# A change to a kernel

A Trainium2 kernel in Tile. Each change is traced through the code before it is run; then its result is given, and at the end why.

## The inputs

From the reference program:

~~~python
D_MODEL = 1024
BATCH = 1
SEQ = 256
DEPTH = 1
MEM_LEN = 256
CHUNK = 64
ML_HEADS = 4
ML_DV = D_MODEL // ML_HEADS
ML_DQK = ML_DV // 2
ML_QK_W = ML_HEADS * ML_DQK
ML_V_W = ML_HEADS * ML_DV
GDN_DK = 128
GDN_DV = 128
GDN_QK_HEADS = D_MODEL // GDN_DK
GDN_V_HEADS = 2 * GDN_QK_HEADS
GDN_QK_W = GDN_QK_HEADS * GDN_DK
GDN_V_W = GDN_V_HEADS * GDN_DV
GDN_CONV_CH = 2 * GDN_QK_W + GDN_V_W
CONV_K = 4
XA_HEADS = 4
XA_DH = D_MODEL // XA_HEADS
N_EXPERTS = 32
TOP_K = 4
D_EXPERT = D_MODEL
SWIGLU_LIMIT = 7.0
SWIGLU_ALPHA = 1.702
MOE_BLOCK = 256
DN_ALPHA = (2 * DEPTH) ** 0.25
DN_BETA = (8 * DEPTH) ** -0.25
LN_EPS = 1e-5
RMS_EPS = 1e-6
IN_SPLITS = (ML_QK_W, ML_QK_W, ML_V_W, ML_V_W, 2 * ML_HEADS,
             GDN_CONV_CH, GDN_V_W, GDN_V_HEADS, GDN_V_HEADS, D_MODEL, D_MODEL)
IN_W = sum(IN_SPLITS)
kernel_name = 'hybrid_mlstm_gdn_xattn_moe_deepnorm'
~~~

The reference program's inputs, by name, type and shape:

~~~text
x: float32 [1, 256, 1024]
mem: float32 [1, 256, 1024]
ln_in_g: float32 [1024]
ln_in_b: float32 [1024]
w_in: float32 [1, 1024, 11304]
ml_gate_bias: float32 [1, 8]
ml_norm_g: float32 [1, 1024]
gdn_conv_w: float32 [1, 4, 4096]
gdn_a_log: float32 [1, 16]
gdn_dt_bias: float32 [1, 16]
gdn_norm_g: float32 [1, 128]
w_branch_ml: float32 [1, 1024, 1024]
w_branch_gdn: float32 [1, 2048, 1024]
w_mix_out: float32 [1, 1024, 1024]
ln1_g: float32 [1, 1024]
ln1_b: float32 [1, 1024]
xa_wq: float32 [1, 1024, 1024]
xa_wk: float32 [1, 1024, 1024]
xa_wv: float32 [1, 1024, 1024]
xa_wo: float32 [1, 1024, 1024]
ln2_g: float32 [1, 1024]
ln2_b: float32 [1, 1024]
w_router: float32 [1, 1024, 32]
b_router: float32 [1, 32]
w_gu: float32 [1, 32, 1024, 2048]
b_gu: float32 [1, 32, 2048]
w_dn: float32 [1, 32, 1024, 1024]
b_dn: float32 [1, 32, 1024]
ln3_g: float32 [1, 1024]
ln3_b: float32 [1, 1024]
~~~

## The kernel

This version passes the check below. Parts that the changes do not touch are left out, as marked.

~~~python
from contextlib import ExitStack
import concourse.bass as bass
import concourse.tile as tile
from concourse import mybir
from concourse._compat import with_exitstack
F32 = mybir.dt.float32
F32R = mybir.dt.float32r
BF16 = mybir.dt.bfloat16
I32 = mybir.dt.int32
U32 = mybir.dt.uint32
AF = mybir.ActivationFunctionType
OP = mybir.AluOpType
AX = mybir.AxisListType
PSUM = bass.MemoryType.PSUM
DRAM = bass.MemoryType.DRAM
S = 256
D = 1024
KT = 8
CH = 64
NCH = S // CH
HQ = 8
# ... lines 22 to 53 left out
        self.first, self.last, self.evac, self.before, self.after = first, last, evac, before, after
        self.ps, self.half_evac = None, None
@with_exitstack
def tile_layer(ctx: ExitStack, tc: tile.TileContext, A, out, stop=None):
# ... lines 58 to 67 left out
    sm = ctx.enter_context(tc.tile_pool(name="small", bufs=2))
# ... lines 69 to 75 left out
    mk_pool = lctx.enter_context(tc.tile_pool(name="mix_small", bufs=1))
    def ps_proj(name):
        return psum.tile([128, 512], F32, name=name, tag="pp", bufs=3)
    def ps_misc(name):
        return psum.tile([128, 512], F32, name=name, tag="pt", bufs=5)
    def a1(shape, dt, name):
        return act1.tile(shape, dt, name=name, tag="a1")
    def a2(shape, dt, name):
        return act2.tile(shape, dt, name=name, tag="a2")
# ... lines 85 to 92 left out
    def load(b, by_cols=False):
        b.raw = wpool.tile([128, KT, 256], F32, name="w_raw", tag="w_raw", bufs=2)
        b.hi, b.lo = [], []
        for c in range(2 if by_cols else 0):
            cs = slice(c * 128, (c + 1) * 128)
# ... lines 98 to 103 left out
    def split_part(b, c):
# ... lines 105 to 110 left out
        nc.scalar.copy(hi, raw)
# ... lines 112 to 114 left out
    def half(b, c, ks=None):
        xh, xl = b.x
        if b.ps is None:
            if b.last and not b.half_evac:
                b.ps = ps_proj("ps_proj").rearrange("p (c t) -> p c t", c=2)
            else:
                b.ps = [ps_proj("ps_proj0")[:, :256], ps_misc("ps_proj1")[:, :256]]
        cs = slice(c * 128, (c + 1) * 128)
        o = b.ps[c] if isinstance(b.ps, list) else b.ps[:, c]
        for k in ks or range(KT):
            st, sp = b.first and k == 0, b.last and k == KT - 1
            if b.tm:
                wh, wl = b.hi[k // 4][:, k % 4], b.lo[k // 4][:, k % 4]
                nc.tensor.matmul(o, xh[:, k, cs], wh, start=st, stop=False, skip_group_check=True)
                nc.tensor.matmul(o, xh[:, k, cs], wl, start=False, stop=False, skip_group_check=True)
                nc.tensor.matmul(o, xl[:, k, cs], wh, start=False, stop=sp, skip_group_check=True)
            else:
                wh, wl = b.hi[c][:, k], b.lo[c][:, k]
                nc.tensor.matmul(o, wh, xh[:, k], start=st, stop=False, skip_group_check=True)
# ... lines 134 to 141 left out
    def drain(g):
        if g in sides:
            for _ in g:
# ... lines 145 to 184 left out
    def evac_now(gen):
        for _ in gen:
            pass
    ident = const.tile([128, 128], F32, name="ident")
    imj = mk_pool.tile([128, 128], F32, name="imj")
# ... lines 190 to 205 left out
    def affine_col(dst, src, g, b, on_act):
        if on_act:
            nc.scalar.activation(dst, src, AF.Identity, bias=b, scale=g)
        else:
            nc.vector.tensor_scalar(dst, src, g, b, op0=OP.mult, op1=OP.add)
    def transpose_split(src, hi, lo, gb=None):
        for kp in range(KT // 2):
            ps = ps_misc("ps_tr").rearrange("p (k t) -> p k t", k=2)
            for t in range(2):
                for k in range(2):
                    nc.tensor.transpose(ps[:, k, t * 128:(t + 1) * 128],
                                        src[:, t, (2 * kp + k) * 128:(2 * kp + k + 1) * 128], ident)
            h = ps
            if gb is not None:
                h = t2([128, 2, S], "hT")
                for k in range(2):
                    c = 2 * kp + k
                    affine_col(h[:, k], ps[:, k], gb[:, c:c + 1], gb[:, 8 + c:9 + c], bool(k))
            nc.scalar.copy(hi[:, 2 * kp:2 * kp + 2], h)
            nc.vector.tensor_sub(lo[:, 2 * kp:2 * kp + 2], h, hi[:, 2 * kp:2 * kp + 2])
            yield
    def gen_affine(gb, g, b, n):
        bcast_row(gb[:, 0], g)
        bcast_row(gb[:, 1], b)
        for _ in range(n):
            yield
        for t in range(2):
            yield
            nc.vector.tensor_mul(hres[:, t], hres[:, t], gb[:, 0])
            yield
            nc.vector.tensor_add(hres[:, t], hres[:, t], gb[:, 1])
    def small_params():
        P = {}
        P["gb_r"] = t2([16, 128], "gb_r")
        for i, nm in enumerate(("ln_in_g", "ln_in_b")):
            nc.gpsimd.dma_start(P["gb_r"][8 * i:8 * i + 8], A[nm].rearrange("(k p) -> k p", p=128))
        rb = P["rb"] = mk_pool.tile([128, 2], F32, name="rb")
        nc.gpsimd.memset(rb, 0.0)
        def col(dst, ap, off, n, step):
            nc.gpsimd.dma_start(dst, bass.AP(tensor=ap.tensor, offset=ap.offset + off, ap=[[step, n], [1, 1]]))
        col(rb[0:4, 0:1], A["ml_gate_bias"], 0, 4, 1)
        col(rb[64:68, 0:1], A["ml_gate_bias"], 4, 4, 1)
        for par in range(2):
            col(rb[96 + 8 * par:104 + 8 * par, 0:1], A["gdn_dt_bias"], par, 8, 2)
            col(rb[96 + 8 * par:104 + 8 * par, 1:2], A["gdn_a_log"], par, 8, 2)
        P["smif"] = mk_pool.tile([128, KT, 8], F32, name="smif")
        P["sgab"] = mk_pool.tile([128, KT, 32], F32, name="sgab")
        nc.gpsimd.dma_start(P["smif"], w_in[:, MIF0:MIF0 + 8].rearrange("(k p) c -> p k c", p=128))
        nc.gpsimd.dma_start(P["sgab"], w_in[:, GA0:GA0 + 32].rearrange("(k p) c -> p k c", p=128))
        P["cw_r"] = t2([128, 128], "cw_r")
        nc.gpsimd.dma_start(P["cw_r"], A["gdn_conv_w"][0].rearrange("j (t c) -> (j t) c", c=128))
        P["ng_r"] = t2([9, 128], "ng_r")
        nc.gpsimd.dma_start(P["ng_r"][0:8], A["ml_norm_g"][0].rearrange("(t c) -> t c", c=128))
        nc.gpsimd.dma_start(P["ng_r"][8:9], A["gdn_norm_g"])
        return P
    P = small_params()
    wsm = a2([128, KT, 128], F32, "wsm")
    wsm_s = a2([128, 2, KT, 128], F32R, "wsm_s")
    wsm_hi, wsm_lo = wsm_s[:, 0], wsm_s[:, 1]
    nc.gpsimd.memset(wsm, 0.0)
    mask128 = mk_pool.tile([128, 128], F32, name="mask128")
    nc.vector.tensor_scalar(mask128, imj, 0.0, NEG, op0=OP.is_lt, op1=OP.mult)
    mask_t = mk_pool.tile([128, CH], F32, name="mask_t")
    mask_n = mk_pool.tile([128, CH], F32, name="mask_n")
    for par in range(2):
        q = slice(par * 64, par * 64 + 64)
# ... lines 272 to 285 stand in the diff
    nc.gpsimd.tensor_copy(wsm[:, :, 0:4], P["smif"][:, :, 0:4])
    nc.gpsimd.tensor_copy(wsm[:, :, 64:68], P["smif"][:, :, 4:8])
    gab = P["sgab"].rearrange("p k (w h two) -> p k w two h", w=2, two=2)
    for par in range(2):
        nc.gpsimd.tensor_copy(wsm[:, :, 96 + 8 * par:104 + 8 * par], gab[:, :, 0, par])
        nc.gpsimd.tensor_copy(wsm[:, :, 32 + 8 * par:40 + 8 * par], gab[:, :, 1, par])
    hT_hi = a1([128, KT, S], F32R, "hT_hi")
    hT_lo = a1([128, KT, S], F32R, "hT_lo")
    memT_hi = a1([128, KT, S], F32R, "memT_hi")
    memT_lo = a1([128, KT, S], F32R, "memT_lo")
    kT_sp = a1([128, KT, S], F32, "kT_sp")
    kT_d = dram.tile([128, KT * S], F32, name="kT_d")
    memT_d = dram.tile([2, 128, KT * S], F32R, name="memT_d")
    C = {}
    def gen_ln_in():
        st = sm.tile([128, 2, 2, 6], F32, name="ln_st0")
        mv = sm.tile([128, 2, 4], F32, name="ln_mv0")
        for _ in range(LY0):
            yield
        for t in range(2):
            for i in range(2):
                nc.vector.bn_stats(st[:, t, i], hres[:, t, i * 512:(i + 1) * 512])
            nc.vector.bn_aggr(mv[:, t, 0:2], st[:, t])
        nc.scalar.activation(mv[:, :, 2], mv[:, :, 1], AF.Sqrt, bias=eps_ln)
        nc.vector.reciprocal(mv[:, :, 3], mv[:, :, 2])
        for _ in range(LY1):
            yield
        for t in range(2):
            nc.vector.tensor_scalar(hres[:, t], hres[:, t], mv[:, t, 0:1], mv[:, t, 3:4], op0=OP.subtract, op1=OP.mult)
        pg = ps_misc("ps_gbin")
        nc.tensor.transpose(pg[:, :16], P["gb_r"], ident[:16, :16])
        gbc = mk_pool.tile([128, 16], F32, name="gbc_in")
        nc.vector.tensor_copy(gbc, pg[:, :16])
        for _ in range(LY):
            yield
        for i, _ in enumerate(transpose_split(hres, hT_hi, hT_lo, gbc)):
            if i % LK == LK - 1:
                yield
    def ev_xk(u):
        def f(ps):
            nc.scalar.copy(kT_sp[:, 2 * u:2 * u + 2], ps)
            if u == 3:
                for i, m in enumerate((memT_hi, memT_lo)):
                    nc.gpsimd.dma_start(memT_d[i], m.rearrange("p k t -> p (k t)"))
                nc.gpsimd.dma_start(kT_d, kT_sp.rearrange("p k t -> p (k t)"))
            return
            yield
        return f
    def gen_rows0():
        fac = C["fac"] = mk_pool.tile([128, 1], F32, name="fac")
        nc.scalar.activation(fac, P["rb"][:, 1:2], AF.Exp)
        nc.vector.tensor_scalar(fac, fac, -1.0, None, op0=OP.mult)
        nc.scalar.copy(wsm_hi, wsm)
        nc.vector.tensor_sub(wsm_lo, wsm, wsm_hi)
# ... lines 340 to 347 stand in the diff
        nc.tensor.transpose(pv[:, 128:137], P["ng_r"], ident[:9, :9])
        cw = C["cw"] = mk_pool.tile([128, 4, 32], F32, name="cw")
        nc.vector.tensor_copy(cw, pv[:, 0:128].rearrange("p (j t) -> p j t", j=4))
        ng = C["ng"] = mk_pool.tile([128, 9], F32, name="ng")
        nc.vector.tensor_copy(ng, pv[:, 128:137])
        return
        yield
    def gen_rows():
        rb, fac = P["rb"], C["fac"]
        ps = ps_misc("ps_small")
        for k in range(KT):
            nc.tensor.matmul(ps[:, :S], wsm_hi[:, k], hT_hi[:, k], start=k == 0, stop=False)
            nc.tensor.matmul(ps[:, :S], wsm_hi[:, k], hT_lo[:, k], start=False, stop=False)
            nc.tensor.matmul(ps[:, :S], wsm_lo[:, k], hT_hi[:, k], start=False, stop=k == KT - 1)
        stack = C["stack"] = mk_pool.tile([96, S], F32, name="stack")
        nc.vector.memset(stack, 0.0)
        L = slice(64, 112)
        R = a2([128, 8, S], F32, "row_tmp")
        rows, sp_u, sp_w, sp_l, cum, dmul = (R[:, i] for i in range(6))
        li = R[0:MH, 6]
        bcum = R[0:MH, 7]
        nc.vector.tensor_scalar(rows[L], ps[L, :S], rb[L, 0:1], sgn[L], op0=OP.add, op1=OP.mult)
        nc.vector.tensor_scalar(li, ps[0:4, :S], rb[0:4, 0:1], None, op0=OP.add)
        nc.scalar.activation(sp_w[L], rows[L], AF.Abs)
        nc.scalar.activation(sp_u[L], sp_w[L], AF.Exp, scale=-1.0)
        nc.vector.memset(dmul, 1.0)
        for c in range(NCH):
            nc.vector.memset(dmul[96:128, c * CH:c * CH + 1], 0.0)
        nc.vector.tensor_scalar(sp_w[L], sp_u[L], 1.0, None, op0=OP.add)
        for _ in range(RY[0]):
            yield
        nc.scalar.activation(sp_l[L], sp_w[L], AF.Ln)
        nc.vector.scalar_tensor_tensor(sp_u[L], sp_w[L], 1.0, sp_u[L], op0=OP.subtract, op1=OP.subtract)
        nc.vector.reciprocal(sp_w[L], sp_w[L])
        for _ in range(RY[1]):
            yield
        nc.scalar.activation(stack[32:48], ps[32:48, :S], AF.Sigmoid)
        nc.vector.tensor_mul(sp_u[L], sp_u[L], sp_w[L])
        nc.vector.tensor_sub(sp_l[L], sp_l[L], sp_u[L])
        nc.vector.scalar_tensor_tensor(rows[L], rows[L], 0.0, sp_l[L], op0=OP.max, op1=OP.add)
        nc.vector.tensor_scalar(rows[L], rows[L], fac[L], None, op0=OP.mult)
        nc.vector.tensor_tensor_scan(cum[L], dmul[L], rows[L], 0.0, op0=OP.mult, op1=OP.add)
# ... lines 390 to 396 stand in the diff
        nc.scalar.copy(bcum, cum[64:68])
        for _ in range(RY[3]):
# ... lines 399 to 413 stand in the diff
        for _ in range(RY[4]):
            yield
        ma = rows[0:MH]
        nc.vector.tensor_sub(ma, li, bcum)
        nc.vector.memset(sp_u[0:MH], 0.0)
        mc = sp_l[0:MH]
        nc.vector.tensor_tensor_scan(mc, sp_u[0:MH], ma, 0.0, op0=OP.add, op1=OP.max)
        mcs = C["mcs"] = mk_pool.tile([32 + MH, S], F32R, name="mcs")
        nc.gpsimd.memset(mcs.bitcast(F32), 0.0)
        nc.scalar.copy(mcs[0:MH], mc)
        mfl = sp_w[0:MH]
        nc.vector.tensor_add(mfl, bcum, mc)
        for _ in range(RY[5]):
            yield
        nc.vector.tensor_sub(mcs[32:32 + MH], mc, mcs[0:MH])
        pe = ps_misc("ps_gtot")
        pe1 = pe[:, :NCH * HV].rearrange("p (c h) -> p c h", c=NCH)
        for c in range(NCH):
            nc.tensor.matmul(pe1[:, c], gam[:, c * CH + CH - 1:c * CH + CH].to_broadcast([16, 128]),
                             r16.rearrange("r p h -> r h p"), start=True, stop=True)
        pc = pe[:, 128:144].rearrange("p (t q h) -> p t q h", t=2, q=2)
        for t in range(2):
            nc.tensor.transpose(pc[:, t, 0], ma[:, t * 128:(t + 1) * 128], ident[:MH, :MH])
            nc.tensor.transpose(pc[:, t, 1], mfl[:, t * 128:(t + 1) * 128], ident[:MH, :MH])
        egt = C["egt"] = mk_pool.tile([128, NCH, HV], F32, name="egt")
        nc.scalar.activation(egt, pe1, AF.Exp)
        mflo = C["mflo"] = mk_pool.tile([128, 2, MH], F32, name="mflo")
        nc.scalar.activation(mflo, pc[:, :, 1], AF.Exp, scale=-1.0)
        mcol = C["mcol"] = mk_pool.tile([128, 2, MH], F32, name="mcol")
        nc.vector.tensor_copy(mcol, pc[:, :, 0])
    def gen_decay():
        gcol, gam = C["gcol"], C["gsp"]
        e_t = C["e_t"] = a2([128, HQ, NCH, CH], F32, "e_t")
        e_n = C["e_n"] = a2([128, HQ, NCH, CH], F32, "e_n")
        et2 = e_t.rearrange("p h c i -> p (h c) i")
        en2 = e_n.rearrange("p h c i -> p (h c) i")
        for hp in range(4):
            pd = ps_misc("ps_dec").rearrange("p (h c i) -> p h c i", h=2, c=NCH)
# ... lines 452 to 463 stand in the diff
            ms = slice(16 * hp, 16 * hp + 16)
            nc.scalar.activation(en2[:, ms], en2[:, ms], AF.Exp)
            nc.scalar.activation(et2[:, ms], et2[:, ms], AF.Exp)
    kq, vP, kdt = [], [], []
    ss = mk_pool.tile([128, NCH, 16], F32, name="ss")
    one_col = mk_pool.tile([128, 63], F32, name="one_col")
    nc.gpsimd.memset(one_col, 0.0)
    nc.gpsimd.memset(one_col[:, 31:32], 1.0)
    ss_sel = mk_pool.tile([64, 8, 2], F32, name="ss_sel")
    nc.gpsimd.memset(ss_sel, 0.0)
    for hh in range(2):
        p = slice(32 * hh, 32 * hh + 8)
        nc.gpsimd.tensor_copy(ss_sel[p, :, hh], ident[p, p])
    b2 = mk_pool.tile([128, NCH, HQ], F32, name="b2")
    begam = mk_pool.tile([128, NCH, HQ], F32, name="begam")
    rbeta = mk_pool.tile([128, NCH, HQ], F32, name="rbeta")
    def conv_taps(ps, ch0):
        cw = C["cw"]
        y = t2([128, 2, S], "cv_y")
        for c in range(2):
            nc.scalar.activation(y[:, c], ps[:, c], AF.Copy, scale=cw[:, 3, ch0 + c:ch0 + c + 1])
        for j in range(1, 4):
            for c in range(2):
                nc.vector.scalar_tensor_tensor(y[:, c, j:], ps[:, c, :S - j], cw[:, 3 - j, ch0 + c:ch0 + c + 1],
                                               y[:, c, j:], op0=OP.mult, op1=OP.add)
        return y
    def ev_k(u, is_q):
        def f(ps):
            if not kq:
                for i in range(2):
                    kq.append(a2([128, 4, NCH, 2, CH], F32, f"kq{i}"))
                    kdt.append(a2([128, 4, NCH, 128], F32, f"kdt{i}"))
            y = conv_taps(ps, 2 * u + (0 if is_q else 8))
            yield
            g, h0 = u // 2, 2 * (u % 2)
            own = kq[g][:, h0:h0 + 2, :, int(is_q)].rearrange("p h c i -> p (h c) i")
            nc.scalar.activation(own, y.rearrange("p h (c i) -> p (h c) i", i=CH), AF.Silu)
            if not is_q:
                dup = a1([128, 8, 2, CH], F32, "kdup")
                nc.gpsimd.tensor_copy(dup, own[:, :, None, :].to_broadcast([128, 8, 2, CH]))
            sq = t2([128, 2, S], "k_sq")
            nc.scalar.activation(sq.rearrange("p h (c i) -> p (h c) i", i=CH), own, AF.Square)
            yield
            yield
            if "ps_ss" not in C:
                C["ps_ss"] = ps_misc("ps_ss")[:64, :S]
            r = u + (0 if is_q else 4)
            for hh in range(2):
                nc.tensor.matmul(C["ps_ss"][32 * hh:32 * hh + 32], one_col[:, 31 - r:63 - r], sq[:, hh],
                                 start=r == 0, stop=r == 7)
            if is_q:
                return
            for hh in range(2):
                if u == 3 and hh:
                    p = ps_misc("ps_ssc")[:, :NCH * 16].rearrange("p (c h) -> p c h", c=NCH)
                    for c in range(NCH):
                        for par in range(2):
                            nc.tensor.matmul(p[par * 64:par * 64 + 64, c], ss_r[:, c * CH:(c + 1) * CH],
                                             ss_sel.rearrange("r a b -> r (a b)"), start=True, stop=True)
                    nc.vector.tensor_copy(ss, p)
                pk = ps_misc("ps_kt").rearrange("p (c d) -> p c d", c=NCH)
# ... lines 525 to 529 left out
                if KD[2 * u + hh]:
                    nc.vector.tensor_mul(kdt[g][:, h0 + hh], pk,
                                         C["edec"][:, :, 2 * u + hh:2 * u + hh + 1].to_broadcast([128, NCH, 128]))
                for c in range(0 if KD[2 * u + hh] else NCH):
                    nc.scalar.activation(kdt[g][:, h0 + hh, c], pk[:, c], AF.Copy,
                                         scale=C["edec"][:, c, 2 * u + hh:2 * u + hh + 1])
                yield
        return f
    def gen_kk():
        e_t, e_n, gcol = C["e_t"], C["e_n"], C["gcol"]
        yield
        t = sm.tile([128, NCH, HQ], F32, name="b2_t")
        nc.vector.tensor_scalar(t, ss[:, :, HQ:], 1e-6, None, op0=OP.add)
        nc.vector.reciprocal(b2, t)
        nc.vector.tensor_mul(b2, b2, gcol[:, :, 1])
        nc.scalar.activation(t, t, AF.Sqrt)
        nc.vector.reciprocal(t, t)
        nc.vector.tensor_mul(rbeta, t, gcol[:, :, 1])
        nc.vector.tensor_mul(begam, b2, C["egam"])
        for hh in range(HQ):
            pk = ps_misc("ps_kk").rearrange("p (c w i) -> p c w i", c=NCH, w=2)
            kv = kq[hh // 4][:, hh % 4]
            for c in range(NCH):
                for par in range(2):
                    nc.tensor.matmul(pk[par * 64:par * 64 + 64, c], kv[:, c, 0], kv[:, c].rearrange("p w i -> p (w i)"),
                                     start=True, stop=True)
            nc.vector.tensor_mul(e_n[:, hh], e_n[:, hh], b2[:, :, hh][:, :, None].to_broadcast([128, NCH, CH]))
            nc.vector.tensor_mul(e_n[:, hh], e_n[:, hh], pk[:, :, 0])
            nc.vector.tensor_mul(e_t[:, hh], e_t[:, hh], pk[:, :, 1])
            yield
    def gen_inv():
        a_n = C["e_n"]
# ... lines 562 to 573 left out
        for _ in range(4):
            yield
        for j in range(31):
            n = 31 - j
            nc.vector.tensor_tensor(t1[:, :n, :j + 1], am[:, j + 1:, j:j + 1].to_broadcast([128, n, j + 1]),
                                    xm[:, j:j + 1, :j + 1].to_broadcast([128, n, j + 1]), op=OP.mult)
            nc.vector.tensor_sub(xm[:, j + 1:, :j + 1], xm[:, j + 1:, :j + 1], t1[:, :n, :j + 1])
            if j % JY == JY - 1:
                yield
        nc.vector.tensor_copy(xmt, xm.rearrange("p i j -> p j i"))
        x_t = C["x_t"] = a2([128, HQ * NCH, CH], F32, "x_t")
        for par in range(2):
            nc.gpsimd.memset(x_t[par * 64 + 32:par * 64 + 64, :, 0:32], 0.0)
        xt_d = dram.tile([4, 32, 32, 32], F32, name="xt_d")
        x_d = dram.tile([2, 32, 32, 32], F32, name="x_d")
        nc.gpsimd.dma_start(xt_d.rearrange("q m j i -> (q m) j i"), xmt)
        for par in range(2):
            nc.gpsimd.dma_start(x_d[par], xm[par * 64:par * 64 + 32])
        x_n = [t2([128, 16, 32], "x_n") for _ in range(2)]
        for q in (1, 3, 0, 2):
            b = q % 2
            nc.gpsimd.dma_start(x_t[q * 32:(q + 1) * 32, :, b * 32:b * 32 + 32], xt_d[q].rearrange("m j i -> j m i"))
        for par in range(2):
            for hf in range(2):
                nc.gpsimd.dma_start(x_n[hf][par * 64:par * 64 + 32],
                                    x_d[par, hf * 16:hf * 16 + 16].rearrange("m i j -> i m j"))
        for _ in range(IY):
            yield
        for hf in range(2):
            ms = slice(hf * 16, hf * 16 + 16)
            w_s = t2([128, 16, 32], "w_s")
            pw = ps_misc("ps_w").rearrange("p (m i) -> p m i", i=32)
            for m in range(16):
                mm = hf * 16 + m
                for p0 in (0, 64):
                    nc.tensor.matmul(pw[p0:p0 + 32, m], an2[p0 + 32:p0 + 64, mm, 0:32], x_t[p0 + 32:p0 + 64, mm, 32:64],
                                     start=True, stop=True)
            for p0 in (0, 64):
                nc.vector.tensor_copy(w_s[p0:p0 + 32], pw[p0:p0 + 32])
            yield
            py = ps_misc("ps_y").rearrange("p (m i) -> p m i", i=32)
            for m in range(16):
                for p0 in (0, 64):
                    nc.tensor.matmul(py[p0:p0 + 32, m], x_n[hf][p0:p0 + 32, m], w_s[p0:p0 + 32, m], start=True, stop=True)
            for p0 in (0, 64):
                nc.vector.tensor_scalar(x_t[p0:p0 + 32, ms, 32:64], py[p0:p0 + 32], -1.0, None, op0=OP.mult)
            yield
    def ev_v(u):
        def f(ps):
            if not vP:
                for i in range(2):
                    vP.append(a2([128, 4, NCH, 128], F32, f"vP{i}"))
            y = conv_taps(ps, 16 + 2 * u)
            yield
            vt = t2([128, NCH, 2, CH], "v_t")
            nc.scalar.activation(vt.rearrange("p c a i -> p a c i"), y.rearrange("p a (c i) -> p a c i", i=CH), AF.Silu)
            yield
            yield
            pv = ps_misc("ps_vt").rearrange("p (c d) -> p c d", c=NCH)
            for c in range(NCH):
                nc.tensor.transpose(pv[:, c], vt[:, c].rearrange("p a i -> p (a i)"), ident)
            for c in range(NCH):
                nc.scalar.activation(vP[u // 4][:, u % 4, c], pv[:, c], AF.Copy, scale=rbeta[:, c, u:u + 1])
# ... lines 637 to 642 stand in the diff
        egam, egt = C["egam"], C["egt"]
        st = a2([128, HQ, 2, 128], F32, "state")
        for c in range(NCH):
            V = {}
            def key_state(g):
                gs = slice(4 * g, 4 * g + 4)
                p = ps_misc("ps_ks").rearrange("p (h d) -> p h d", h=4)
                for k in range(4):
                    for par in range(2):
                        nc.tensor.matmul(p[par * 64:par * 64 + 64, k], kq[g][:, k, c, 0], st[:, 4 * g + k, par],
                                         start=True, stop=True)
                t1 = t2([128, 4, 128], "sc_t")
                nc.vector.tensor_mul(t1, p, begam[:, c, gs][:, :, None].to_broadcast([128, 4, 128]))
# ... lines 656 to 668 stand in the diff
                        for par in range(2):
                            nc.tensor.matmul(p[par * 64:par * 64 + 64, k], kq[g][:, k, c, 1], st[:, 4 * g + k, par],
                                             start=True, stop=True)
                    nc.vector.tensor_mul(vP[g][:, :, c], p, egam[:, c, gs][:, :, None].to_broadcast([128, 4, 128]))
            def update(g):
                gs = slice(4 * g, 4 * g + 4)
                if c + 1 < NCH:
                    if c:
                        nc.vector.tensor_mul(st[:, gs], st[:, gs],
                                             egt[:, c, 8 * g:8 * g + 8].rearrange("p (h a) -> p h a", a=2)[:, :, :, None]
                                             .to_broadcast([128, 4, 2, 128]))
# ... lines 680 to 686 stand in the diff
                            nc.vector.tensor_add(st[:, gs, par], st[:, gs, par], pd[par])
                        else:
                            nc.vector.tensor_copy(st[:, gs, par], pd[par])
# ... lines 690 to 704 stand in the diff
            if c:
                key_state(0)
                yield
                key_state(1)
            solve(0)
            yield
            solve(1)
            update(0)
            yield
            update(1)
            output(0)
            yield
            output(1)
        t = sm.tile([128, NCH, HQ], F32, name="os_t")
        nc.vector.tensor_scalar(t, ss[:, :, :HQ], 128e-6, 128e-12, op0=OP.mult, op1=OP.add)
        nc.vector.scalar_tensor_tensor(t, oss, 1.0 / 128.0, t, op0=OP.mult, op1=OP.add)
        nc.scalar.activation(t, t, AF.Sqrt)
        nc.vector.reciprocal(t, t)
        oT = C["oT"] = [a2([128, KT, S], F32, f"oT{g}") for g in range(2)]
        for g in range(2):
            for c in range(NCH):
                o = vP[g][:, :, c]
                nc.vector.tensor_mul(o, o, t[:, c, 4 * g:4 * g + 4][:, :, None].to_broadcast([128, 4, 128]))
                yield
                p = ps_misc("ps_ot").rearrange("p (h a t) -> p h a t", h=4, a=2)
                for k in range(4):
                    nc.tensor.transpose(p[:, k].rearrange("p a t -> p (a t)"), o[:, k], ident)
                nc.scalar.activation(oT[g].rearrange("p (h a) t -> p h a t", a=2)[:, :, :, c * CH:(c + 1) * CH], p,
                                     AF.Copy, scale=C["ng"][:, 8:9])
    M = {}
    def ev_mqk(u):
        def f(ps):
            if "qk" not in M:
                M["qk"] = a1([128, 2, MH, S], F32, "mqk")
            nc.scalar.activation(M["qk"][:, u // 2, 2 * (u % 2):2 * (u % 2) + 2], ps, AF.Copy,
                                 scale=1.0 if u < 2 else 128.0 ** -0.5)
            return
            yield
        return f
    def ev_mv(u):
        def f(ps):
            if "v" not in M:
                M["v"] = a1([128, 2, MH, 256], F32, "mvt")
            nc.scalar.copy(M["v"][:, :, u], ps)
            return
            yield
        return f
    def gen_mlstm():
        mqk, mvt, mc, mcol, mflo = M["qk"], M["v"], C["mcs"], C["mcol"], C["mflo"]
        hm = M["h"] = a1([128, 2, D], F32, "hm")
        v4 = mk_pool.tile([128, 3, MH, 2], F32, name="ml_v")
        E = {}
        def scores(hd):
            pa = ps_misc("ps_crow")
            nc.tensor.matmul(pa[:, :S], sel_m[:, hd], mc, start=True, stop=True)
            pb = ps_misc("ps_ms")
# ... lines 761 to 763 left out
            nc.vector.tensor_scalar(e[:, 0:256], pa[:, 0:256], -1.0, mcol[:, 0, hd:hd + 1], op0=OP.mult, op1=OP.add)
            nc.vector.tensor_scalar(e[:, 256:384], pa[:, 128:256], -1.0, mcol[:, 1, hd:hd + 1], op0=OP.mult, op1=OP.add)
            ed = e.rearrange("p (a b) -> p a b", a=3)[:, 0::2]
            nc.vector.tensor_add(ed, ed, mask128[:, None, :].to_broadcast([128, 2, 128]))
# ... lines 768 to 770 left out
        def values(hd):
            e = E[hd]
            pn = ps_misc("ps_mn").rearrange("p (t d) -> p t d", t=2)
            pd = ps_misc("ps_md")
            for t in range(2):
# ... lines 776 to 778 left out
                for jt, p in enumerate(pj):
                    nc.tensor.matmul(pd[:, t:t + 1], p, ones[:, 0:1], start=jt == 0, stop=jt == t)
            d = v4[:, 0, hd]
            nc.scalar.activation(d, pd[:, 0:2], AF.Abs)
# ... lines 783 to 811 left out
    def ev_mo(u):
        def f(ps):
# ... lines 814 to 821 left out
            p = ps_misc("ps_hmT").rearrange("p (k t) -> p k t", k=2)
# ... lines 823 to 829 left out
            ks = slice(2 * u, 2 * u + 2)
            nc.scalar.copy(hi[:, ks], sg)
# ... lines 832 to 841 left out
    def ev_gz(u):
        def f(ps):
            drain(C["scan"])
            if len(og) <= u // 4:
                og.append((a2([128, KT, S], F32R, f"og_hi{u // 4}"), a2([128, KT, S], F32R, f"og_lo{u // 4}")))
# ... lines 847 to 849 left out
            ks = slice(2 * (u % 4), 2 * (u % 4) + 2)
            nc.vector.tensor_mul(sg, sg, C["oT"][u // 4][:, ks])
            yield
            nc.scalar.copy(hi[:, ks], sg)
# ... lines 854 to 864 left out
    def ev_yg(u):
        def f(ps):
# ... lines 867 to 869 left out
            ks = slice(2 * u, 2 * u + 2)
# ... lines 871 to 873 left out
            nc.scalar.copy(mT[0][:, ks], sg)
# ... lines 875 to 878 left out
    LN = {}
    def ev_res(which, u):
        def f(ps, t=slice(0, 2)):
            if which not in LN:
                LN[which] = (sm.tile([128, 2, 4, 6], F32, name=f"ln_st{which}"), sm.tile([128, 2, 4], F32, name=f"ln_mv{which}"))
            cs = slice(u * 256, (u + 1) * 256)
            nc.vector.scalar_tensor_tensor(hres[:, t, cs], hres[:, t, cs], ALPHA, ps, op0=OP.mult, op1=OP.add)
            for i in (range(2) if isinstance(t, slice) else [t]):
# ... lines 887 to 890 left out
    def ev_norm(which):
        def f(ps, t):
            for _ in ev_res(which, 3)(ps, t):
                pass
            st, mv = LN[which]
            nc.vector.bn_aggr(mv[:, t, 0:2], st[:, t])
            nc.scalar.activation(mv[:, t, 2:3], mv[:, t, 1:2], AF.Sqrt, bias=eps_ln)
            nc.vector.reciprocal(mv[:, t, 3:4], mv[:, t, 2:3])
            nc.vector.tensor_scalar(hres[:, t], hres[:, t], mv[:, t, 0:1], mv[:, t, 3:4], op0=OP.subtract, op1=OP.mult)
# ... lines 900 to 927 left out
    def spin(n):
        for _ in range(n):
            nc.tensor.matmul(idle[:, :128], ident, ident, start=True, stop=True)
    spin(SPIN[0])
    trs = [ps_misc("ps_tr").rearrange("p (k t) -> p k t", k=2) for _ in range(4)]
# ... lines 933 to 936 left out
    for i, ps in enumerate(trs):
        ks = slice(2 * i, 2 * i + 2)
        nc.scalar.copy(memT_hi[:, ks], ps)
# ... lines 940 to 947 left out
    def start_kk():
        def g():
            yield from gen_kk()
            yield from gen_inv()
            while C.get("v_done", 0) < HQ:
# ... lines 953 to 1011 left out
    def load_expert_tile():
# ... lines 1013 to 1030 left out
        else:
            k = i - 8
            for q in range(2) if n == NE * 12 - 1 else [slice(0, 2)]:
# ... lines 1034 to 1057 left out
    def gen_ln1():
        pg2 = ps_misc("ps_g2")
# ... lines 1060 to 1063 left out
        for _ in range(LN1Y):
# ... lines 1065 to 1070 left out
    def gen_router():
        pb = ps_misc("ps_rb")
# ... lines 1073 to 1079 left out
        nc.vector.tensor_reduce(id4, ident.rearrange("p (g e) -> p e g", g=4), axis=AX.X, op=OP.add)
        RT["w"] = wr
        nc.vector.tensor_mul(wr, wr, gbc[:, 16:24][:, :, None].to_broadcast([128, KT, NE]))
        yield
        dg = RT["dg"] = [t2([128, 4, 128], "diag") for _ in range(2)]
# ... lines 1085 to 1088 left out
    def ev_xv(u):
        def f(ps):
            if "v" not in XA:
                XA["v"] = a1([128, 2, D], F32, "xv")
            nc.scalar.copy(XA["v"][:, :, u * 256:(u + 1) * 256], ps)
# ... lines 1094 to 1096 left out
    def attention(hd, q):
# ... lines 1098 to 1100 left out
        pss = ps_misc("ps_xs").rearrange("p (t m) -> p t m", t=2)
# ... lines 1102 to 1114 left out
        ppt = ps_misc("ps_xpt").rearrange("p (m t) -> p m t", m=2)
# ... lines 1116 to 1119 left out
        nc.scalar.copy(pT, ppt)
        yield
        po = ps_misc("ps_xo").rearrange("p (d t) -> p d t", d=2)
# ... lines 1123 to 1126 left out
        ks = slice(2 * hd, 2 * hd + 2)
        nc.scalar.copy(XA["o"][0][:, ks], po)
# ... lines 1129 to 1150 left out
        b.before = fetch(R1)
# ... lines 1152 to 1162 left out
    for b in wo_b[:2]:
        b.ps = [(ps_proj if b is wo_b[0] else ps_misc)("ps_proj%d" % c)[:, :256] for c in range(2)]
# ... lines 1165 to 1179 left out
    wo_b[2].ps = [(ps_misc if c else ps_proj)("ps_proj%d" % c)[:, :256] for c in range(2)]
# ... lines 1181 to 1200 left out
    moe = ctx.enter_context(tc.tile_pool(name="moe", bufs=1, reuse_waits="tile"))
# ... lines 1202 to 1205 left out
    def to_zT(t, ps2):
        for kq in range(2):
# ... lines 1208 to 1211 left out
            (nc.vector.tensor_copy if t and kq else nc.scalar.copy)(zT[:, 4 * kq:4 * kq + 4, t * 128:(t + 1) * 128], ps)
    def logits(t, ps):
        for k in range(KT):
            q = slice(k % 4 * NE, k % 4 * NE + NE)
            nc.tensor.matmul(ps[q, 0:128], RT["w"][:, k], zT[:, k, t * 128:(t + 1) * 128], start=k < 4, stop=k >= 4,
                             tile_position=(0, k % 4 * NE))
        row = t2([128, 128], "lg_r")
# ... lines 1219 to 1224 left out
    to_zT(0, [ps_misc("ps_zT") for _ in range(2)])
# ... lines 1226 to 1229 left out
    def ps_x(name):
        return psum.tile([128, 512], F32, name=name, tag="px", bufs=2)
# ... lines 1232 to 1241 left out
    def gu_bias(e, i):
        w = ps_gu("ps_u" if i else "ps_g")
        for n in range(2):
            g = 2 * i + n
            nc.tensor.matmul(w[n * 64:n * 64 + 64],
                             ident[g * 32:(g + 1) * 32, g * 32 + e:g * 32 + e + 1].to_broadcast([NE, CAP]),
# ... lines 1248 to 1260 left out
    def selection(b, t):
        if b not in XG:
            XG[b] = (moe.tile([128, 2, EB, CAP], F32, name="oh"), moe.tile([128, KT, EB, CAP], F32, name="xg"), {})
        nc.vector.tensor_tensor(XG[b][0][:, t], io64[:, None, :].to_broadcast([128, EB, CAP]),
                                pos[:, t, b * EB:(b + 1) * EB][:, :, None].to_broadcast([128, EB, CAP]), op=OP.is_equal)
# ... lines 1266 to 1282 left out
    def choose(t, lg):
        nc.vector.max(top[:, t], lg)
        nc.vector.max_index(tix[:, t], top[:, t], lg)
        nc.vector.tensor_tensor(oh4[:, t], io32[:, None, :].to_broadcast([128, 4, NE]),
                                tix[:, t, 0:4][:, :, None].to_broadcast([128, 4, NE]), op=OP.is_equal)
        with nc.allow_low_precision("counts of 0 and 1"):
            nc.vector.tensor_reduce(rtb[:, t], oh4[:, t].rearrange("p k e -> p e k"), axis=AX.X, op=OP.add)
    def slots(t):
        nc.tensor.matmul(pp[:, t], tri, rtb[:, t], start=not t, stop=True, skip_group_check=True)
        nc.vector.scalar_tensor_tensor(pos[:, t], pp[:, t], 1.0, rtb[:, t], op0=OP.add, op1=OP.mult)
# ... lines 1293 to 1296 left out
    to_zT(1, [ps_gu("ps_zT") for _ in range(2)])
# ... lines 1298 to 1317 left out
    def gather_rest():
# ... lines 1319 to 1323 left out
        nc.scalar.copy(cnt, pp[:, 2])
# ... lines 1325 to 1335 left out
    def gates():
        nc.vector.tensor_tensor(w4, top[:, :, 0:4], top[:, :, 0:1].to_broadcast([128, 2, 4]), op=OP.subtract)
        nc.scalar.activation(w4, w4, AF.Exp)
        nc.vector.tensor_reduce(wsum[:, :, 0], w4, axis=AX.X, op=OP.add)
        nc.vector.reciprocal(wsum[:, :, 1], wsum[:, :, 0])
        nc.vector.tensor_mul(w4, w4, wsum[:, :, 1:2].to_broadcast([128, 2, 4]))
        for t in range(2):
            nc.vector.tensor_mul(oh4[:, t], oh4[:, t], w4[:, t][:, :, None].to_broadcast([128, 4, NE]))
        nc.vector.tensor_reduce(gate, oh4.rearrange("p t k e -> p t e k"), axis=AX.X, op=OP.add)
        nc.vector.tensor_scalar(ov, cnt, float(CAP), None, op0=OP.is_gt)
        nc.vector.memset(zr32, 0.0)
        nc.vector.tensor_tensor_scan(rank, zr32, ov, 0.0, op0=OP.add, op1=OP.add)
        nc.vector.tensor_copy(nov, rank[0:1, NE - 1:NE])
        nc.vector.scalar_tensor_tensor(gov, pos, float(CAP), gate, op0=OP.is_gt, op1=OP.mult)
    def gates_transposed():
# ... lines 1351 to 1354 left out
        nc.vector.tensor_copy(g2[:, :, :, 0:NE], gate[:, :, None, :].to_broadcast([128, 2, 2, NE]))
# ... lines 1356 to 1359 left out
    def swiglu(pg, pu):
        g = t2([128, 512], "sw_g")
        nc.vector.tensor_scalar(g, pg, 7.0, None, op0=OP.min)
# ... lines 1363 to 1366 left out
        nc.vector.scalar_tensor_tensor(g, u, 1.0, g, op0=OP.add, op1=OP.mult)
        nc.vector.tensor_mul(g, g, sg)
        return g
    def combine(e, ct, y, ts=range(2)):
        for t in ts:
            for n in range(2):
                q = slice(n * 64, n * 64 + 64)
# ... lines 1374 to 1379 left out
    def last_norm(gb3, yo):
# ... lines 1381 to 1385 left out
        def scaled(t, n):
            ns = slice(n * 512, (n + 1) * 512)
            nc.vector.scalar_tensor_tensor(yo[:, t, ns], pacc[t][n], mv3[:, t, 0:1], gb3[:, 0, ns],
                                           op0=OP.subtract, op1=OP.mult)
        def shifted(t, n):
            ns = slice(n * 512, (n + 1) * 512)
            nc.vector.scalar_tensor_tensor(yo[:, t, ns], yo[:, t, ns], sd3[:, t:t + 1], gb3[:, 1, ns],
                                           op0=OP.mult, op1=OP.add)
        def store(t, n):
            ns = slice(n * 512, (n + 1) * 512)
# ... lines 1396 to 1415 left out
    def overflow(n_ov, cur, ovt, brow, ovw):
        hT, aT = ovt[:, 0], ovt[:, 1]
        sel = moe.tile([128, NE], F32, name="ov_sel")
        gc = moe.tile([128, 4], F32, name="ov_gc")
        scr = moe.tile([128, NE], F32, name="ov_scr")
        eid = moe.tile([1, 1], I32, name="ov_eid")
        with tc.For_i(0, n_ov, 1):
            nc.vector.scalar_tensor_tensor(sel, rank, cur, ov, op0=OP.is_equal, op1=OP.mult)
            nc.vector.tensor_scalar(cur, cur, 1.0, None, op0=OP.add)
            for t in range(2):
                nc.vector.scalar_tensor_tensor(scr, gov[:, t], 1.0, sel, op0=OP.mult, op1=OP.mult,
                                               accum_out=gc[:, t:t + 1])
            nc.vector.scalar_tensor_tensor(scr, io32, 1.0, sel, op0=OP.mult, op1=OP.mult, accum_out=gc[:, 2:3])
            nc.vector.tensor_copy(eid, gc[0:1, 2:3])
# ... lines 1430 to 1432 left out
            for t in range(2):
# ... lines 1434 to 1439 left out
                for j in range(2):
# ... lines 1441 to 1456 left out
                    nc.scalar.copy(aT[:, 4 * j:4 * j + 4].rearrange("p b s -> p (b s)"), pa)
# ... lines 1458 to 1464 left out
                for n in range(2):
                    ysb = t2([128, 512], "ov_ys")
                    nc.scalar.activation(ysb, py[n], AF.Copy, scale=gc[:, t:t + 1])
                    nc.vector.tensor_add(pacc[t][n], pacc[t][n], ysb)
            last_norm(gb3, yo)
    def front(e):
# ... lines 1471 to 1474 left out
        def gated():
            for t in range(2):
                nc.vector.tensor_scalar(og[:, t], oh[:, t, ei:ei + 1].to_broadcast([128, 2, CAP]),
# ... lines 1478 to 1480 left out
        pg, pu = [gu_bias(e, i) for i in range(2)] if e else gu0
        for k in range(KT):
            for w, c0 in ((pg, 0), (pu, D)):
# ... lines 1484 to 1499 left out
        a = swiglu(pg, pu)
        if e == 0:
            for t in range(2):
                for n in range(2):
                    q = slice(n * 64, n * 64 + 33)
# ... lines 1505 to 1507 left out
    def turn(a):
# ... lines 1509 to 1513 left out
        nc.scalar.copy(aT.rearrange("p b n s -> p (b n s)"), pa)
# ... lines 1515 to 1522 left out
    def down(e, aT):
        wt = W["t"]
        py = ps_x("ps_y")
# ... lines 1526 to 1531 left out
        nc.scalar.copy(y, py)
        return y
    aT = ct = None
    for e in range(NE):
        while W["n"] < min(NE * 12, 12 * e + 8 + RING - (e == 0)):
            load_expert_tile()
        if e == NE - 1:
# ... lines 1539 to 1548 left out
            ovw = [a1([128, 2 * D], F32, "ov_w") for _ in range(2)]
# ... lines 1550 to 1583 left out
~~~

## The check

Each version is built for the chip and then run in the instruction-level simulator with its race detector on. The run must end, and the outputs must be finite and agree with the reference within bounds. A version can fail by a data race, a semaphore race, a deadlock, NaN or inf, wrong values, a read of memory that it has not written, or a refusal by the build. The simulator fills memory that was never written with NaN and refuses most reads of bytes that still belong to an earlier tile. Tile gives a tile its slot at its first write; tiles of one tag take their slots in the order in which the code first writes them, while other ready work may be reordered; a deadlock over slots is found when the kernel is built.

## Change 1, to the kernel above

~~~diff
--- before.py
+++ after.py
@@ -272,14 +272,21 @@
         nc.vector.tensor_scalar(mask_t[q], imj[q, par * 64:par * 64 + 64], 0.0, NEG, op0=OP.is_lt, op1=OP.mult)
         nc.vector.tensor_scalar(mask_n[q], imj[q, par * 64:par * 64 + 64], 0.0, NEG, op0=OP.is_ge, op1=OP.mult)
     sel_m = mk_pool.tile([32 + MH, MH, 128], F32R, name="sel_m")
-    sel_t = a2([48, HQ * 128 + S], F32R, "sel_p")
-    sel_p = sel_t[:, :HQ * 128].rearrange("r (h a j) -> r h a j", h=HQ, a=2)
+    sel_t = a2([48, 3 * HQ // 2 * 128 + S], F32R, "sel_p")
+    sel_p = sel_t[:, :3 * HQ // 2 * 128].rearrange("r (h a j) -> r h a j", h=3 * HQ // 2, a=2)
     r16 = mk_pool.tile([16, 2, HQ], F32, name="r16")
     nc.vector.tensor_copy(r16, ident[:16, :16].rearrange("r (p h) -> r p h", p=2))
-    rst = mk_pool.tile([96, 2, 3, HQ], F32, name="rst")
+    r16x = mk_pool.tile([16, 2, HQ], F32, name="r16x")
+    for par in range(2):
+        for od in range(2):
+            nc.vector.tensor_copy(r16x.rearrange("r p (h o) -> r p h o", o=2)[:, par, :, od],
+                                  r16.rearrange("r p (h o) -> r p h o", o=2)[:, par ^ od, :, od])
+    rst = mk_pool.tile([96, 2, 5, HQ], F32, name="rst")
     nc.vector.memset(rst, 0.0)
     for q in range(3):
         nc.vector.tensor_copy(rst[32 * q:32 * q + 16, :, q, :], r16)
+    for q in (0, 2):
+        nc.vector.tensor_copy(rst[32 * q:32 * q + 16, :, 3 + q // 2, :], r16x)
     sgn = mk_pool.tile([128, 1], F32, name="sgn")
     nc.vector.memset(sgn[:96], -1.0)
     nc.vector.memset(sgn[96:], 1.0)
@@ -340,8 +347,10 @@
         nc.gpsimd.memset(sel_t.bitcast(F32), 0.0)
         nc.gpsimd.memset(sel_m.bitcast(F32), 0.0)
         for q in (0, 32):
-            nc.gpsimd.tensor_copy(sel_p[q:q + 16],
-                                  r16.rearrange("r p h -> r h p")[:, :, :, None].to_broadcast([16, HQ, 2, 64]))
+            nc.gpsimd.tensor_copy(sel_p[q:q + 16, :HQ],
+                                  r16x.rearrange("r p h -> r h p")[:, :, :, None].to_broadcast([16, HQ, 2, 64]))
+            nc.gpsimd.tensor_copy(sel_p[q:q + 16, HQ:],
+                                  r16.rearrange("r p (h o) -> r o h p", o=2)[:, 1, :, :, None].to_broadcast([16, HQ // 2, 2, 64]))
             nc.gpsimd.tensor_copy(sel_m[q:q + MH], ident[:MH, :MH][:, :, None].to_broadcast([MH, MH, 128]))
         pv = ps_misc("ps_vec")
         nc.tensor.transpose(pv[:, 0:128], P["cw_r"], ident)
@@ -390,7 +399,7 @@
         for _ in range(RY[2]):
             yield
         nc.scalar.copy(stack[0:16], cum[96:112])
-        gsp = C["gsp"] = sel_t[:, HQ * 128:]
+        gsp = C["gsp"] = sel_t[:, 3 * HQ // 2 * 128:]
         nc.scalar.copy(gsp[0:16], stack[0:16])
         nc.vector.tensor_copy(stack[64:80].rearrange("r (c i) -> r c i", i=CH),
                               cum[96:112].rearrange("r (c i) -> r c i", i=CH)[:, :, CH - 1:CH].to_broadcast([16, NCH, CH]))
@@ -399,15 +408,15 @@
             yield
         gam = stack[0:16]
         nc.vector.tensor_sub(gsp[32:48], gam, gsp[0:16])
-        pg = ps_misc("ps_gcol")[:, :NCH * 24].rearrange("p (c q h) -> p c q h", c=NCH, q=3)
+        pg = ps_misc("ps_gcol")[:, :NCH * 40].rearrange("p (c q h) -> p c q h", c=NCH, q=5)
         for c in range(NCH):
             for par in range(2):
                 nc.tensor.matmul(pg[par * 64:par * 64 + 64, c], stack[:, c * CH:(c + 1) * CH],
                                  rst[:, par], start=True, stop=True)
-        gcol = C["gcol"] = mk_pool.tile([128, NCH, 3, HQ], F32, name="gcol")
+        gcol = C["gcol"] = mk_pool.tile([128, NCH, 5, HQ], F32, name="gcol")
         nc.vector.tensor_copy(gcol, pg)
         edec = C["edec"] = mk_pool.tile([128, NCH, HQ], F32, name="edec")
-        nc.vector.tensor_sub(edec, gcol[:, :, 2], gcol[:, :, 0])
+        nc.vector.tensor_sub(edec, gcol[:, :, 4], gcol[:, :, 3])
         nc.scalar.activation(edec, edec, AF.Exp)
         egam = C["egam"] = mk_pool.tile([128, NCH, HQ], F32, name="egam")
         nc.scalar.activation(egam, gcol[:, :, 0], AF.Exp)
@@ -452,12 +461,18 @@
             for k in range(2):
                 nc.tensor.matmul(pd[:, k], sel_p[:, 2 * hp + k].rearrange("r a j -> r (a j)"), gam,
                                  start=True, stop=True)
+            px = ps_misc("ps_dex")[:, :S].rearrange("p (c i) -> p c i", c=NCH)
+            nc.tensor.matmul(px, sel_p[:, HQ + hp].rearrange("r a j -> r (a j)"), gam, start=True, stop=True)
             hs = slice(2 * hp, 2 * hp + 2)
-            gc = gcol[:, :, 0, hs].rearrange("p c h -> p h c")
+            gc = gcol[:, :, 3, hs].rearrange("p c h -> p h c")
             nc.vector.tensor_tensor(e_t[:, hs], pd, gc[:, :, :, None].to_broadcast([128, 2, NCH, CH]), op=OP.subtract)
             ms = slice(8 * hp, 8 * hp + 8)
-            nc.vector.scalar_tensor_tensor(en2[:, ms], et2[:, ms], -1.0, mask_n[:, None, :].to_broadcast([128, 8, CH]),
+            nc.vector.tensor_tensor(e_n[:, 2 * hp + 1], gcol[:, :, 0, 2 * hp + 1][:, :, None].to_broadcast([128, NCH, CH]), px,
+                                    op=OP.subtract)
+            nc.vector.scalar_tensor_tensor(e_n[:, 2 * hp], e_t[:, 2 * hp], -1.0, mask_n[:, None, :].to_broadcast([128, NCH, CH]),
                                            op0=OP.mult, op1=OP.add)
+            nc.vector.tensor_tensor(e_n[:, 2 * hp + 1], e_n[:, 2 * hp + 1], mask_n[:, None, :].to_broadcast([128, NCH, CH]),
+                                    op=OP.add)
             nc.vector.tensor_tensor(et2[:, ms], et2[:, ms], mask_t[:, None, :].to_broadcast([128, 8, CH]), op=OP.add)
             yield
         for hp in range(2):
@@ -637,6 +652,8 @@
             C["v_done"] = C.get("v_done", 0) + 1
         return f
     oss = mk_pool.tile([128, NCH, HQ], F32, name="oss")
+    def place(k, par):
+        return slice((par ^ (k % 2)) * 64, (par ^ (k % 2)) * 64 + 64)
     def gen_scan():
         x_t = C["x_t"].rearrange("p (h c) i -> p h c i", h=HQ)
         attn = C["e_t"]
@@ -656,13 +673,14 @@
                 nc.vector.tensor_sub(vP[g][:, :, c], vP[g][:, :, c], t1)
             def solve(g):
                 gs = slice(4 * g, 4 * g + 4)
-                p = ps_misc("ps_vn").rearrange("p (h d) -> p h d", h=4)
+                p = [ps_misc("ps_vn")[:, :256].rearrange("p (h d) -> p h d", h=2) for _ in range(2)]
                 for k in range(4):
                     for par in range(2):
                         q = slice(par * 64, par * 64 + 64)
-                        nc.tensor.matmul(p[q, k], x_t[q, 4 * g + k, c], vP[g][q, k, c], start=True, stop=True)
+                        nc.tensor.matmul(p[k % 2][place(k, par), k // 2], x_t[q, 4 * g + k, c], vP[g][q, k, c], start=True, stop=True)
                 V[g] = t2([128, 4, 128], "vn")
-                nc.scalar.copy(V[g], p)
+                for i in range(2):
+                    nc.scalar.copy(V[g].rearrange("p (h o) d -> p o h d", o=2)[:, i], p[i])
                 if c:
                     p = ps_misc("ps_qs").rearrange("p (h d) -> p h d", h=4)
                     for k in range(4):
@@ -680,7 +698,7 @@
                     pd = [ps_misc("ps_ds").rearrange("p (h d) -> p h d", h=4) for _ in range(2)]
                     for k in range(4):
                         for par in range(2):
-                            q = slice(par * 64, par * 64 + 64)
+                            q = place(k, par)
                             nc.tensor.matmul(pd[par][:, k], kdt[g][q, k, c], V[g][q, k], start=True, stop=True)
                     for par in range(2):
                         if c:
@@ -690,15 +708,18 @@
             def output(g):
                 gs = slice(4 * g, 4 * g + 4)
                 o = vP[g][:, :, c]
-                p = ps_misc("ps_o").rearrange("p (h d) -> p h d", h=4)
+                p = [ps_misc("ps_o")[:, :256].rearrange("p (h d) -> p h d", h=2) for _ in range(2)]
                 for k in range(4):
                     for par in range(2):
-                        q = slice(par * 64, par * 64 + 64)
-                        nc.tensor.matmul(p[q, k], attn[q, 4 * g + k, c], V[g][q, k], start=True, stop=True)
-                if c:
-                    nc.vector.tensor_add(o, o, p)
-                else:
-                    nc.vector.tensor_copy(o, p)
+                        q = place(k, par)
+                        nc.tensor.matmul(p[k % 2][par * 64:par * 64 + 64, k // 2], attn[q, 4 * g + k, c], V[g][q, k],
+                                         start=True, stop=True)
+                o2 = vP[g].rearrange("p (h o) c d -> p o h c d", o=2)[:, :, :, c]
+                for i in range(2):
+                    if c:
+                        nc.vector.tensor_add(o2[:, i], o2[:, i], p[i])
+                    else:
+                        nc.vector.tensor_copy(o2[:, i], p[i])
                 osq = t2([128, 4, 128], "o_sq")
                 nc.scalar.activation(osq, o, AF.Square)
                 nc.vector.tensor_reduce(oss[:, c, gs], osq, axis=AX.X, op=OP.add)
~~~

### Trace

1. Hunks in order.
- H1: `sel_t` grows to [48, 1536+256] (tag a2). New `r16x`. `rst` goes from 3 to 5 slots.
- H2: `sel_p[:, :8]` is filled from `r16x`, `sel_p[:, 8:12]` from the odd columns of `r16`.
- H3: `gsp` offset becomes 1536.
- H4: `pg` and `gcol` get 5 slots (160 columns). `edec` uses slots 4 and 3.
- H5: new PSUM tile `px` (tag pt). `e_t` uses slot 3. `e_n` is built per head parity.
- H6: `place(k, par)`.
- H7: `solve` writes two pt tiles at `place`, with two copies into `V[g]`.
- H8: `update` reads at `place`.
- H9: `output` reads at `place` and writes two pt tiles.

2. Layout. Index h is 0..7, par picks partition half `par*64`, and row r = par*8+h holds that gate. For odd h, `place` gives half `par^1`. The g offset 4g is even, so k%2 equals h%2. After the change `V`, `kdt` and `attn` must be half-swapped for odd h, while `x_t`, `vP`, `e_n`, `b2`, `begam`, `egam` stay unswapped.

3. H1 sizes. `sel_t` is 1792×4 = 7168 bytes per partition. `e_t` in the same tag is 8×4×64×4 = 8192, so the slot size holds. `r16x` adds 64 bytes, `rst` 128, `gcol` 256.

4. `r16x[r, par, 2h'+od] = r16[r, par^od, 2h'+od]`. Four copies cover both par and both od. For h=3, par=0 the one sits at row 11; for h=2, par=0 at row 2. `rst` slot 3 (q=0) is written on rows 0:16, where `stack` holds gamma. Slot 4 (q=2, `3 + 2//2`) is written on rows 64:80, the chunk-end gamma. The rest comes from `memset(rst, 0.0)`. So slot 3 is swapped gamma and slot 4 swapped end gamma.

5. H2 and H3. `sel_p[q:q+16, :HQ]` has shape [16,8,2,64], as does the broadcast of `r16x` as "r h p". The second source, "r o h p" at `[:, 1]`, is [16,4,2] broadcast to [16,4,2,64], so entry 8+hp selects rows par*8+2hp+1, unswapped. Both copies follow `memset(sel_t.bitcast(F32), 0.0)` on GpSimd and overlap it, a dependency Tile tracks. The memset also zeroes `gsp` rows 16:32, and `gsp` spans columns 1536:1792, clear of `sel_p`.

6. H4. Each matmul writes 64 partitions × 40 columns, with `rst[:, par]` contiguous at 5×8 = 40. Four chunks make 160 columns, inside one bank. Each is start and stop, so a later clear of bits loses no partial sum. All use contraction rows 0:96. `edec` = slot 4 − slot 3 is swapped. Do the `kdt` values it scales depend on the half? `dup` broadcasts `own` twice, shape [128,8,2,CH], so the key is the same on both halves; lines 525 to 529, which fill `pk`, are left out. `kdt` for odd h then carries decay of par on half par^1, which matches step 2. `egam` stays on slot 0, and `gen_kk` stays on slot 1.

7. H5 values, hp=1 (h=2,3). `pd[:,0]` half a holds gamma row a*8+2, and `pd[:,1]` holds row (a^1)*8+3. `gc` slot 3 has the same swap, so `e_t` = gamma_i − gamma_partition in the swapped layout. `e_n[:,2]` = −`e_t[:,2]` + `mask_n`, read before `mask_t` is added on the last line, as in the old order. `e_n[:,3]` = `gcol[:,:,0,3]` − `px` + `mask_n`, where `px` half a holds row a*8+3. That equals the old −(pd − gc) + mask, unswapped. Both masks use `imj[q, par*64:...]`, the same triangle on each half, so the swap does not disturb them. All eight h are written over hp = 0..3.

8. H5 legality. `px` is 128×256 fp32, operands F32R like the `pd` matmuls. Its reader has one PSUM input, as the Trainium skill's PSUM page requires of VectorE. The other new DVE ops start both SBUF inputs at partition 0. `pd` and `px` are both read before the `yield`.

9. `gen_kk`: `e_t[:, hh] *= pk[:, :, 1]`. Both par matmuls use identical `kv` operands, so `pk` is the same on both halves and the swapped `e_t` stays consistent.

10. H7 by hand. k=0: par 0 writes `p[0][0:64,0]` from rows 0:64, par 1 writes `p[0][64:128,0]` from rows 64:128. k=1: par 0 writes `p[1][64:128,0]` from rows 0:64, par 1 writes `p[1][0:64,0]` from rows 64:128. k=2 and k=3 repeat this in column block 1. Do two row tiles write one bank × quadrant? In `p[0]` quadrants 0–1 see only rows 0:64 and quadrants 2–3 only rows 64:128. In `p[1]` it is reversed but equally exclusive. The Trainium skill's PSUM page records the measured collision for different row tiles on one bank × quadrant. It also quotes a guide that says row tiles cannot share a bank at once, without naming quadrants. The two-tile split keeps every bank × quadrant on one row tile; only the bank-wide reading is left open, and the old single tile had that sharing too. Row position follows the operands' start partition and column position the output's, so (0,64) and (64,0) are legal per the TensorE page. The copies fill `V[g]` heads {0,2} from `p[0]` and {1,3} from `p[1]`, every byte written.

11. H8. `pd[par][:, k]` contracts `kdt[g][q]` with `V[g][q]` at q = place, both holding par there. The state comes out unswapped. Bank `pd[0]` now gets rows 0:64 for k=0 and rows 64:128 for k=1, over all quadrants. Issue order by row tile: (k0,p0) bank0/low, (k0,p1) bank1/high, (k1,p0) bank0/high, (k1,p1) bank1/low, (k2,p0) bank0/low. Before the change `pd[0]` saw only low rows and `pd[1]` only high rows; the two tiles gave each row tile its own bank.

12. Is anything ordering (k0,p0) against (k1,p0)? They write different columns of one tile from one engine, TensorE, and only queue order links them. Matmuls on different row groups run concurrently a few ns apart. (k1,p0) follows (k0,p1) on the high rows, yet no semaphore ties it to the completion of (k0,p0) on the low rows. These writes cover 128 columns on all four quadrants of one bank from two row tiles, the case step 10 cites as a collision. It first occurs at c=0 in `update(0)`, since `c + 1 < NCH`.

13. H9. `p[0]` half par is fed by rows par; `p[1]` half par by rows par^1. Each bank × quadrant has one row tile. Output lands unswapped, and `o2[:, i]` selects heads of parity i to match `p[i]`.

14. Slots. `solve` holds two pt tiles plus `ps_qs`, then `update` two, out of 5 bufs. Each is released by readers issued in the same function, so no cycle shows. How long other generators hold their tiles rests partly on left-out lines.

15. Weighing. Values and coverage close in steps 4 to 13. The one fault is in `update`: the line `q = place(k, par)` mixes row tiles inside `pd[0]` and `pd[1]` with nothing but queue order between them. The intervening matmul could hide it in timing, which leaves some chance of a pass. The forecast is a PSUM bank conflict reported as a race on the first chunk.

Verdict before the run: it fails with a data race (chance of passing: 27 in 100).

### Result

The version failed with a data race.

~~~text
PsumBankConflict: PSUM bank conflict (core 0): PE WRITE(ps_ds_3194) and the earlier PE WRITE(ps_ds_3194) both use PSUM bank 3, partitions 0-31, and nothing orders them: the earlier instruction is PE instruction #1991 and engine PE is only synchronized with PE instructions through #1958. PSUM collision: two Tensor Engine matmuls from different row tiles (stationary operands at SBUF partitions 0 and 64, tiling mode 64x128) write the same PSUM bank quadrant (partitions 0-127 and 0-127) without ordering. The PE array runs different row tiles of one tiling mode concurrently; on trn2 this is NRT error 1004 (PSUM_COLLISION) at 4 or more fp32 columns per matmul and silently wrong sums at 1-2 columns.
Prior Instruction I-3196 :  PE Matmult wait:S[Activation_49]>=238 out=[dt.float32@ps_ds_3194_set:[[512, 128], [1, 128]]] in=[dt.float32@vn_3137_set:[[512, 64], [1, 128]], dt.float32@kdt0_689_set:[[2048, 64], [1, 128]]] start_tensor_calc=True stop_tensor_calc=True tile_size=(64, 128) tile_position=(0, 0) 
Current Instruction I-3198 :  PE Matmult wait:S[Activation_49]>=239 out=[dt.float32@ps_ds_3194_set+128:[[512, 128], [1, 128]]] in=[dt.float32@vn_3137_set+32896:[[512, 64], [1, 128]], dt.float32@kdt0_689_set+131584:[[2048, 64], [1, 128]]] start_tensor_calc=True stop_tensor_calc=True tile_size=(64, 128) tile_position=(64, 0) 
~~~

## Trying a fix

Step 12 found this fault: bank 3 holds `ps_ds_3194`, where I-3196 (`k` 0, `par` 0) has tile_position (0, 0) and I-3198, at +128 (`k` 1, `par` 0), has (64, 0). The bank must follow the row half, `par ^ (k % 2)`, and its readers must follow too.

~~~diff
--- before.py
+++ after.py
@@ -700,10 +700,14 @@
                         for par in range(2):
                             q = place(k, par)
-                            nc.tensor.matmul(pd[par][:, k], kdt[g][q, k, c], V[g][q, k], start=True, stop=True)
+                            nc.tensor.matmul(pd[par ^ (k % 2)][:, k], kdt[g][q, k, c], V[g][q, k], start=True, stop=True)
+                    st2 = st.rearrange("p (h o) a d -> p o h a d", o=2)
                     for par in range(2):
-                        if c:
-                            nc.vector.tensor_add(st[:, gs, par], st[:, gs, par], pd[par])
-                        else:
-                            nc.vector.tensor_copy(st[:, gs, par], pd[par])
+                        for i in range(2):
+                            s2 = st2[:, i, 2 * g:2 * g + 2, par]
+                            pd2 = pd[par ^ i].rearrange("p (h o) d -> p o h d", o=2)[:, i]
+                            if c:
+                                nc.vector.tensor_add(s2, s2, pd2)
+                            else:
+                                nc.vector.tensor_copy(s2, pd2)
             def output(g):
                 gs = slice(4 * g, 4 * g + 4)
~~~

`pd[0]` now takes only stationary rows 0 to 63 and `pd[1]` only rows 64 to 127, so neither bank mixes row tiles. Four reads put both parities of all four heads back into the unswapped state, and the count of PSUM tiles stays the same. The remaining risks are the strided views and a fault in the swapped values or in `output` that the early stop hid; the trace found both consistent, so a pass is likely. Chance of passing: 88 in 100.

The patched version passed the check.

The run confirms that the fault is gone and that the values hold. The patch cures it: each of `pd[0]` and `pd[1]` is fed from one half, with no order added and the change kept. It gives up two whole-tile evacuations per call of `update` for four half-size ones. "The bank must follow the row half" is too strong, since synchronising the two row tiles would also do. The patched version was not run on a chip.

## Why change 1 failed

The rule that decides stands in the message and in the Trainium skill's PSUM page: two TensorE writes from different row tiles of one tiling mode into one bank × quadrant can collide unless they are synchronised. The passing kernel was protected by `q = slice(par * 64, par * 64 + 64)`, which tied `pd[par]` to one row tile.

The skill records error 1004 on trn2 from 4 fp32 columns up, and these matmuls write 128; a chip is exposed too (not run).

The trace in hindsight. Steps 11 and 12 decided it, and they hold: they listed bank and row tile per matmul and named the pair in `pd[0]`.

The doubt in step 15, that the matmul in between could hide the pair, is settled for the check: the message counts ordering, not timing. The patched version leaves `solve` and `output` unchanged, so the bank-wide doubt of step 10 does not trip the simulator; the chip is not run. Step 6 rested on the left-out lines that fill `pk`, step 14 on tiles of other generators; the patched version's values and build support both. The run showed no second fault.

To carry over. When a change moves the start partition of a row-tiled matmul's operands, list for each PSUM tile which row tile writes each bank × quadrant, including matmuls whose output line did not change. Where two row tiles of one tiling mode would write one bank × quadrant, keep them apart, as choosing the bank by the operands' half in `pd[par ^ (k % 2)]` does, or synchronise them.
